# A change to a kernel

A Trainium2 kernel in Tile. Each change is traced through the code before it is run; then its result is given, and at the end why.

## The inputs

From the reference program:

~~~python
D_MODEL = 1024
BATCH = 1
SEQ = 512
DEPTH = 2
DEC_BATCH = 8
DEC_SEQ = 4
PAST_LEN = 2048
PAGE_SIZE = 128
N_HEADS = 16
HEAD_DIM = D_MODEL // N_HEADS
D_FF = 4 * D_MODEL
CONV_WIDTH = 31
N_A = DEPTH // 2
N_B = DEPTH - N_A
Q_BLOCK = 128
LN_EPS = 1e-5
DEEPNORM_ALPHA = (2.0 * DEPTH) ** 0.25
DEEPNORM_BETA = (8.0 * DEPTH) ** -0.25
BIAS_HI = -4.0
BIAS_LO = -9.0
kernel_name = 'yoco_conformer_stickbreaking_decoder_step'
~~~

The reference program's inputs, by name, type and shape:

~~~text
x_prompt: float32 [1, 512, 1024]
x_sample: float32 [8, 4, 1024]
c_prompt: float32 [1, 1024]
c_sample: float32 [8, 1024]
state_conv: float32 [1, 8, 30, 1024]
cache_k: float32 [160, 128, 16, 64]
cache_v: float32 [160, 128, 16, 64]
page_table: int32 [8, 16]
ada_w: float32 [2, 2, 1024, 3072]
ada_b: float32 [2, 2, 3072]
ln_g: float32 [2, 2, 1024]
ln_b: float32 [2, 2, 1024]
mlp_w1: float32 [2, 1024, 4096]
mlp_w2: float32 [2, 4096, 1024]
conv_pw1_w: float32 [1, 1024, 2048]
conv_pw1_b: float32 [1, 2048]
conv_dw_w: float32 [1, 31, 1024]
conv_dw_b: float32 [1, 1024]
conv_ln_g: float32 [1, 1024]
conv_ln_b: float32 [1, 1024]
conv_pw2_w: float32 [1, 1024, 1024]
w_kv: float32 [1024, 2048]
attn_wq: float32 [1, 1024, 1024]
attn_wo: float32 [1, 1024, 1024]
attn_bias: float32 [1, 16]
~~~

## The kernel

This version passes the check below. Parts that the changes do not touch are left out, as marked.

~~~python
import itertools
from contextlib import ExitStack
import concourse.bass as bass
import concourse.tile as tile
from concourse import mybir
from concourse._compat import with_exitstack
F32 = mybir.dt.float32
F32R = mybir.dt.float32r
BF16 = mybir.dt.bfloat16
I32 = mybir.dt.int32
AF = mybir.ActivationFunctionType
ALU = mybir.AluOpType
PSUM = bass.MemoryType.PSUM
DRAM = bass.MemoryType.DRAM
P = 128
D = 1024
KT = 8
T = 512
NS = 8
NQ = 4
ST = NS * NQ
FF = 4096
H = 16
HD = 64
CW = 31
NPG = 16
NPOOL = 160
DEC_COST = 7.0
CLK0 = -20.0
EARLY = 0
SMP_COST = 2.9
LAG = 3
H_CV = 0
H_0A = 0
H_0B = 0
H_1A = 1
A10_LATE = 1
DGB = 4
KTB = 2
STB = 3
LN_PRI = 100
CIN = 0
EIN = 4
CV_COST = 5.0
LN_COST = 16.0
DN_COST = 5.2
ML_COST = 2.6
AT_COST = 16.0
ALPHA = 4.0 ** 0.25
EPS = 1e-5
QSC = 0.125
NEG = -1e30
R_LNG = 12
R_LNB = 16
R_PWB = 20
R_DWB = 22
R_CG = 23
R_CB = 24
R_DW = 25
NR = 56
# ... lines 61 to 104 left out
):
# ... lines 106 to 109 left out
    vec = nc.vector
    dma = nc.sync.dma_start
    pdma = nc.gpsimd.dma_start
    def pool(stack, name, side=None, **kw):
        kw.setdefault("bufs", 1)
        return stack.enter_context(tc.tile_pool(name=name, side=side, **kw))
    base = pool(ctx, "base", "left")
    wp = pool(ctx, "wp", "left")
    pp = pool(ctx, "pp", "left")
    sp = pool(ctx, "sp", "right")
    ps = pool(ctx, "ps", space=PSUM)
    dr = pool(ctx, "dr", space=DRAM)
    done = set()
    def pm(name="pm"):
        return ps.tile([P, 512], F32, tag="pm", bufs=3, name=name)
    def aux(name="aux"):
        return ps.tile([P, 512], F32, tag="aux", bufs=4, name=name)
    def lnp(name):
        return ps.tile([P, 512], F32, tag="ln", bufs=1, name=name)
    def ring(name="ring"):
        return sp.tile([P, 2048], F32, tag="ring", bufs=4, name=name)
    def stmp(shape, name, tag="stmp", bufs=2, dt=F32):
        return sp.tile(shape, dt, tag=tag, bufs=bufs, name=name)
    def tmp(name="tmp"):
        return pp.tile([P, 512], F32, tag="tmp", bufs=4, name=name)
    def vtiles():
        return [pp.tile([P, T], F32, tag="v", bufs=KT, name="v") for _ in range(KT)]
# ... lines 137 to 140 left out
    crow = pl0.tile([32, D], F32, name="crow")
# ... lines 142 to 144 left out
    c1 = base.tile([P, C1_W], F32, name="c1")
# ... lines 146 to 150 left out
    identb = base.tile([P, P], BF16, name="identb")
    causalb = base.tile([P, P], BF16, name="causalb")
    vec.tensor_copy(identb, ident)
    vec.tensor_copy(causalb, c1[:, 224:352])
    ones32 = base.tile([P, 32], F32, name="ones32")
    vec.memset(ones32, 1.0 / D)
    onesm = base.tile([P, P], F32, name="onesm")
    vec.memset(onesm, 1.0)
    meanm = base.tile([P, P], F32, name="meanm")
    vec.memset(meanm, 1.0 / D)
    cmb = base.tile([P, P], F32, name="cmb")
    vec.memset(cmb, 1.0 / 32)
    first_blk = [ring("adaw").rearrange("p (k s c) -> p k s c", k=KT, s=2) for _ in range(4)]
    def ada_load(blk, kt):
        for o in range(2):
            src = ada_w[0, 0, :, o * D + kt * P : o * D + kt * P + P]
            dma(blk[:, :, o, :], src.rearrange("(k p) c -> p k c", p=P))
    ada_load(first_blk[0], 0)
    prow = pl0.tile([64, D], F32, name="prow")
# ... lines 170 to 177 left out
    xs_row = pl0.tile([32, D], F32, name="xs_row")
    pdma(xs_row, x_sample.rearrange("s q d -> (s q) d"))
    csig = pl0.tile([32, D], F32, name="csig")
# ... lines 181 to 184 left out
        for kt in range(1 + hf, 2 + 2 * hf):
            ada_load(first_blk[kt], kt)
    last_act = act(csig, crow, AF.Sigmoid)
    vec.tensor_tensor(csig, csig, crow, op=ALU.mult)
    cT = base.tile([P, KT, 32], F32, name="cT")
    pt = aux("pt_c")
# ... lines 191 to 193 left out
    prm = base.tile([P, NR, KT], F32, name="prm")
    aln = base.tile([P, 8, KT], F32, name="aln")
    def pcol(row, kt):
        return prm[:, row, kt : kt + 1]
    def ada_group(load, bias, name):
# ... lines 199 to 208 left out
        pt = aux("adat_" + name)
# ... lines 210 to 212 left out
        mod = base.tile([P, 16, 9], F32, name="mod_" + name)
# ... lines 214 to 219 left out
    def bias_cols(name, rows):
        b = base.tile([P, 2, KT], F32, name="bc_" + name)
        for i, r in enumerate(rows):
            vec.tensor_copy(b[:, i, :], prm[:, r, :])
        return b
    def ada_a(l, s):
        def load(blk, k):
            dma(blk, ada_w[l, s, k * P : k * P + P, 0 : 2 * D])
        nm = f"A{l}{s}"
        yield from ada_group(load, bias_cols(nm, (l * 6 + s * 3, l * 6 + s * 3 + 1)), nm)
        mod = mods[nm]
        shift, scale = mod[:, 0:8, :], mod[:, 8:16, :]
        a9 = base.tile([P, KT, 9], F32, name="a9_" + nm)
        b9 = base.tile([P, KT, 9], F32, name="b9_" + nm)
# ... lines 234 to 236 left out
        vec.scalar_tensor_tensor(a9, scale, 1.0, g, op0=ALU.add, op1=ALU.mult)
        vec.scalar_tensor_tensor(b9, scale, 1.0, b, op0=ALU.add, op1=ALU.mult)
        vec.tensor_tensor(b9, b9, shift, op=ALU.add)
        mods["ab" + nm] = (a9, b9)
        done.add("ab" + nm)
    def ada_b_(l):
        def load(blk, k):
            dma(blk.rearrange("p (s c) -> p s c", s=2),
                ada_w[l, :, k * P : k * P + P, 2 * D : 3 * D].rearrange("s p c -> p s c"))
        nm = f"B{l}"
        yield from ada_group(load, bias_cols(nm, (l * 6 + 2, l * 6 + 5)), nm)
        mod = mods[nm]
        vec.tensor_scalar_add(mod, mod, 1.0)
        done.add("g" + nm)
    def gate(l, s):
        return mods[f"B{l}"][:, 8 * s : 8 * s + 8, :]
    def wstage(src, k):
        st = wp.tile([P, 2048], F32, tag="stage", bufs=STB, name="stage")
        nc.scalar.dma_start(st.rearrange("p (k c) -> p k c", k=k), src.rearrange("(k p) c -> p k c", p=P))
        return st.rearrange("p (k c) -> p k c", k=k)
    def wsplit(st, c0, cw, wp=wp):
        k = st.shape[1]
        hi = wp.tile([P, k, cw], F32R, tag="whi", bufs=2, name="whi")
        lo = wp.tile([P, k, cw], F32R, tag="wlo", bufs=2, name="wlo")
        nc.scalar.copy(hi, st[:, :, c0 : c0 + cw])
        vec.tensor_tensor(lo, st[:, :, c0 : c0 + cw], hi.bitcast(F32), op=ALU.subtract)
        return hi, lo
    latest = []
    def mm3(out, whi, wlo, xh, xl, start, stop):
        mm(out, whi, xh, start=start, stop=False)
        mm(out, wlo, xh, start=False, stop=False)
        latest[:] = [mm(out, whi, xl, start=False, stop=stop)]
    def order(ins, after):
        tc.add_manual_dep(ins.ins, after.ins.name,
                          mybir.DependencyInfo(mybir.DependencyClass.NoSync, mybir.DependencyReason.DATA), reason="issue order")
        return ins
    def behind(ins):
        return order(ins, latest[0]) if latest else ins
    def split(src, hi, lo, hi_on_act=False):
        if hi_on_act:
            nc.scalar.copy(hi, src)
        else:
            vec.tensor_copy(hi, src)
        vec.tensor_tensor(lo, src, hi.bitcast(F32), op=ALU.subtract)
    def xtiles(tagp="x"):
        hi = [pp.tile([P, T], F32R, tag=tagp + "hi", bufs=KT, name=tagp + "hi") for _ in range(KT)]
        lo = [pp.tile([P, T], F32R, tag=tagp + "lo", bufs=KT, name=tagp + "lo") for _ in range(KT)]
        return hi, lo
    axd = [dr.tile([KT, P, T], F32, name=f"axd{i}") for i in range(2)]
    class Norm:
        def __init__(self, n=4, pl4=None, psum=None):
            self.n, self.psum = n, psum
            self.st = pp.tile([P, 4, KT, 6], F32, tag="bn", bufs=1, name="bn") if n == 4 else pl4.tile(
                [P, n, KT, 6], F32, tag="bn2", bufs=2, name="bn2")
        def add(self, v, k, ts=None, keep=None):
            blocks = range(self.n) if ts is None else range(ts.start // P, ts.stop // P)
            with tc.high_priority(LN_PRI):
                pt = (self.psum or lnp)("lnT")
                for i in blocks:
                    tr(pt[:, i * P : i * P + P], v[:, i * P : i * P + P], ident)
                for i in blocks:
                    vec.bn_stats(self.st[:, i, k, :], pt[:, i * P : i * P + P])
            if keep is not None:
                for i in blocks:
                    nc.scalar.copy(keep[i], pt[:, i * P : i * P + P])
        def aggregate(self, blocks):
            mv = pp.tile([P, 4, 2], F32, tag="mv", bufs=2, name="mv")
            for i in blocks:
                vec.bn_aggr(mv[:, i, :], self.st[:, i].rearrange("p a b -> p (a b)"))
            return mv
        def spread(self, cols, out):
            for i in range(cols.shape[1]):
                dg = pp.tile([P, P], F32, tag="dg", bufs=DGB, name="dg")
                if i % 2:
                    act(dg, ident, AF.Identity, 0.0, cols[:, i : i + 1])
                else:
                    vec.tensor_scalar_mul(dg, ident, cols[:, i : i + 1])
                mm(out[:, i * P : i * P + P], onesm, dg, start=True, stop=True)
        def bands(self, ts):
            b0, b1 = ts.start // P, ts.stop // P
            with tc.high_priority(LN_PRI):
                mv = self.aggregate(range(b0, b1))
                if b1 - b0 == 4:
                    mb, rb = lnp("mb"), pm("rb")
                else:
                    both = (lnp if b0 else pm)("mrb")
                    mb, rb = both[:, 0:256], both[:, 256:512]
                self.spread(mv[:, b0:b1, 0], mb)
                self.spread(rstd_of(mv[:, b0:b1, 1], b1 - b0), rb)
                return mb, rb
    ALL = slice(0, T)
    def parts(halves):
        return (slice(0, 256), slice(256, 512)) if halves else (ALL,)
    def in_turn(chain, ins):
        if chain:
            order(ins, chain[-1])
        chain.append(ins)
    def normed(t, bands, chain):
        mb, rb = bands
        in_turn(chain, vec.tensor_tensor(t, t, mb, op=ALU.subtract))
        in_turn(chain, vec.tensor_tensor(t, t, rb, op=ALU.mult))
    last_rstd = []
    def rstd_of(var, n):
# ... lines 340 to 344 left out
        vec.tensor_scalar(w.bitcast(I32), ve.bitcast(I32), 1, None, op0=ALU.logical_shift_right)
# ... lines 346 to 349 left out
            vec.tensor_tensor(w, w, vh, op=ALU.mult)
            last_rstd[:] = [vec.scalar_tensor_tensor(y, w, 1.5, y, op0=ALU.add, op1=ALU.mult)]
        return y
    def make_h(n, a_col, b_col, nrm=None, halves=False):
        hi, lo = xtiles()
        chain = []
        for ts in parts(halves):
            w = ts.stop - ts.start
            bands = nrm.bands(ts) if nrm else None
            hs = []
            for k in range(KT + LAG):
                if k < KT:
                    t = n[k][:, ts]
                    if bands:
                        normed(t, bands, chain)
                    act(hi[k][:, ts], t, AF.Identity, scale=a_col(k), bias=b_col(k))
                    h = tmp("h")[:, 0:w]
                    latest_act[:] = [act(h, t, AF.Identity, scale=a_col(k), bias=b_col(k))]
                    hs.append(h)
                if k >= LAG:
                    j = k - LAG
                    in_turn(chain, vec.tensor_tensor(lo[j][:, ts], hs[j], hi[j][:, ts].bitcast(F32), op=ALU.subtract))
        return hi, lo
    latest_act = []
    def make_ax(n, i, spill=None):
        for k in range(KT):
            t = n[k] if spill is None else tmp("axs")
            order(act(t, n[k], AF.Identity, scale=aln[:, i, k : k + 1], bias=aln[:, 4 + i, k : k + 1]), latest_act[0])
            if spill is not None:
                pdma(spill[k], t)
    def load_ax(i, k):
        t = tmp("axl")
        pdma(t, axd[i][k])
        return t
    def sbc(col):
        return col.unsqueeze(2).to_broadcast([P, KT, ST])
    def smod(t9):
        return t9[:, :, 0:8].unsqueeze(3).to_broadcast([P, KT, NS, NQ])
    def s4(t):
        return t.rearrange("p k (s q) -> p k s q", q=NQ)
    def sfm(name, tag, bufs=1):
        return sp.tile([P, KT, ST], F32, tag=tag, bufs=bufs, name=name)
    def s_ln(v, psum=aux):
        for step in range(2):
            src = v
            if step:
                src = sfm("ssq", "ssq")
                act(src, v, AF.Square)
            r = stmp([P, ST], "sred", tag="sred")
            vec.tensor_reduce(r, src.rearrange("p k t -> p t k"), axis=mybir.AxisListType.X, op=ALU.add)
            mp = psum("smp")
            mm(mp[:, 0:ST], meanm, r, start=True, stop=True)
            if step == 0:
                vec.tensor_tensor(v, v, mp[:, 0:ST].unsqueeze(1).to_broadcast([P, KT, ST]), op=ALU.subtract)
        y = rstd_of(mp[:, 0:ST], ST)
        vec.tensor_tensor(v, v, y.unsqueeze(1).to_broadcast([P, KT, ST]), op=ALU.mult)
    def s_mod(n, nm):
        a9, b9 = mods["ab" + nm]
        hT = sfm("hT", "hT", 2)
        vec.tensor_tensor(s4(hT), s4(n), smod(a9), op=ALU.mult)
        vec.tensor_tensor(s4(hT), s4(hT), smod(b9), op=ALU.add)
        return hT
    def s_resid(n, i):
        ax = sfm("sax", "sax")
        vec.tensor_tensor(ax, n, sbc(aln[:, i, :]), op=ALU.mult)
        vec.tensor_tensor(ax, ax, sbc(aln[:, 4 + i, :]), op=ALU.add)
        return ax
    def s_post(yT, ax, l, s):
        v = sfm("sv", "sv", 2)
        vec.tensor_tensor(s4(v), s4(yT), smod(gate(l, s)), op=ALU.mult)
        vec.tensor_tensor(v, v, ax, op=ALU.add)
        return v
    def s_dense_k2(hT, nk, src, fin):
        acc = aux("sd_acc")
        n = nk // 2
        for kk in range(n):
            blk = ring("sw")
            dma(blk.rearrange("p (k c) -> p k c", k=2), src(kk))
            for kp in range(2):
                for c in range(2):
                    g = 2 * kp + c
                    mm(acc[32 * g : 32 * g + 32, :], hT[:, kk * 2 + kp, :],
                       blk[:, kp * D + c * 512 : kp * D + c * 512 + 512],
                       start=(kk == 0), stop=(kk == n - 1), tile_position=(0, 32 * g))
            yield SMP_COST
        sb = stmp([P, 512], "sd_sb", tag="s512")
        nc.scalar.copy(sb, acc)
        fin(sb)
        yield 0.1
    def to_fm(sb, name):
        y = aux(name)
        yv = y[:, 0:256].rearrange("p (c t k) -> p c t k", c=2, t=4)
        for t in range(4):
            mm(yv[:, :, t, :], sb[:, t * P : t * P + P], sel2, start=True, stop=True)
        return y[:, 0:256].rearrange("p (k t) -> p k t", k=KT)
    def s_mlp(n, l):
        hT = s_mod(n, f"A{l}1")
        ax = s_resid(n, l * 2)
        s2 = ExitStack()
        h2 = pool(s2, "s2", "right").tile([P, 32, ST], F32, name="h2T")
        for half in range(2):
            acc = aux("w1_acc")
            for k in range(KT):
                blk = ring("sw1")
                dma(blk, mlp_w1[l, k * P : k * P + P, half * 2048 : half * 2048 + 2048])
                for j in range(4):
                    mm(acc[32 * j : 32 * j + 32, :], hT[:, k, :], blk[:, j * 512 : j * 512 + 512],
                       start=(k == 0), stop=(k == KT - 1), tile_position=(0, 32 * j))
                yield SMP_COST
            sb = stmp([P, 512], "w1_sb", tag="s512")
            act(sb, acc, AF.Relu)
            sb2 = stmp([P, 512], "w1_sb2", tag="s512")
            act(sb2, sb, AF.Square)
# ... lines 463 to 467 left out
        res = []
        def fin(sb):
            res.append(s_post(to_fm(sb, "w2_t"), ax, l, 1))
        yield from s_dense_k2(h2, 32, lambda kk: mlp_w2[l, kk * 256 : kk * 256 + 256, :].rearrange("(k p) c -> p k c", p=P), fin)
# ... lines 472 to 475 left out
    a00 = base.tile([P, KT, 9], F32, name="a00")
    b00 = base.tile([P, KT, 9], F32, name="b00")
# ... lines 478 to 495 left out
    def ada_first(kt):
        us = first_mod if kt == 0 else ada_mm(kt)
        vec.tensor_scalar(b00[:, kt, :], us[:, 0:9], pcol(0, kt), None, op0=ALU.add)
        vec.tensor_scalar(a00[:, kt, :], us[:, 32:41], pcol(1, kt), 1.0, op0=ALU.add, op1=ALU.add)
    first_mod = ada_mm(0)
    pt = aux("pt_p")
# ... lines 502 to 510 left out
    wtap = pl.tile([P, KT, 32], F32, name="wtap")
    p0.close()
    utail = pl.tile([P, KT, CW + 1], F32, name="utail")
    vec.memset(utail, 0.0)
    ud = dr.tile([KT, P, T + 32], F32, name="ud")
# ... lines 516 to 519 left out
    ubuf = [plu.tile([P, T], F32, tag="u", bufs=KT, name="u") for _ in range(KT)]
    for k in range(KT):
        pt = pm("xT")
# ... lines 523 to 532 left out
    vec.tensor_tensor(s4(s_h), s4(xsT), smod(a00), op=ALU.mult)
    vec.tensor_tensor(s4(s_h), s4(s_h), smod(b00), op=ALU.add)
# ... lines 535 to 543 left out
    sfull = sl.tile([P, KT, NS, CW + 3], F32, name="sfull")
    su = sfm("su", "su")
    y = vtiles()
    cnrm = Norm()
    raw = {}
    def conv_load(k):
        raw[k] = pld.tile([P, 4, T + 28], F32, tag="ur", bufs=2, name="ur")
        for j in range(4):
            pdma(raw[k][32 * j : 32 * j + 32], ud[k].rearrange("(g c) t -> c g t", g=4)[:, :, j : j + T + 28])
    def conv(k):
        wk = pld.tile([P, 32, 32], F32, tag="wk", bufs=2, name="wk")
        vec.tensor_tensor(wk, sel4.unsqueeze(1).to_broadcast([P, 32, 32]),
                          wtap[:, k, :].unsqueeze(2).to_broadcast([P, 32, 32]), op=ALU.mult)
        for ts in parts(H_CV and k == KT - 1):
# ... lines 558 to 568 left out
        pt = None
# ... lines 570 to 582 left out
    def sconv(c):
        for t in range(NQ):
            prod = stmp([P, 2, NS, CW], "sprod", tag="s512")
            for i in range(2):
                k = 2 * c + i
                vec.tensor_tensor(prod[:, i], sfull[:, k, :, t : t + CW],
                                  prm[:, R_DW : R_DW + CW, k].unsqueeze(1).to_broadcast([P, NS, CW]), op=ALU.mult)
            vec.tensor_reduce(s4(sy)[:, 2 * c : 2 * c + 2, :, t], prod, axis=mybir.AxisListType.X, op=ALU.add)
    def state_out():
        urow = ring("urow")[0:32, 0:D]
        for c in range(2):
            pt = aux("urow")
            for k in range(4):
                tr(pt[0:32, k * P : k * P + P], su[:, c * 4 + k, :], ident)
            vec.tensor_copy(urow[:, c * 512 : c * 512 + 512], pt[0:32, :])
        for s in range(NS):
            dma(new_conv_sample[0, s, CW - 1 - NQ : CW - 1, :], urow[s * NQ : s * NQ + NQ, :])
    early = itertools.chain(ada_b_(0), ada_a(0, 1), *[(ada_b_(1), ada_a(1, 1), ada_a(1, 0))[i] for i in range(EARLY)])
    for c in range(4):
# ... lines 602 to 632 left out
        if c == 0:
# ... lines 634 to 642 left out
            dwr, dwt = [pld.tile([P, D], F32, tag="wk", bufs=2, name=nm) for nm in ("dwr", "dwt")]
# ... lines 644 to 672 left out
    bq = base.tile([P, 8], F32, name="bq")
# ... lines 674 to 681 left out
    nbq = base.tile([P, 2], F32, name="nbq")
    nc.gpsimd.tensor_scalar_mul(nbq, bq[:, 4:6], -1.0)
    ptab = base.tile([1, NS * NPG], I32, name="ptab")
    pdma(ptab, page_table.rearrange("(o s) g -> o (s g)", o=1))
    bias_p = base.tile([P, 2 * H], F32, name="bias_p")
    pdma(bias_p[:, 0:H], attn_bias.to_broadcast([P, H]))
    nc.gpsimd.tensor_scalar_mul(bias_p[:, H:], bias_p[:, 0:H], -1.0)
    def sample():
# ... lines 690 to 695 left out
        vec.tensor_tensor(hT, hT, sy, op=ALU.mult)
# ... lines 697 to 700 left out
        res = []
        def fin(sb):
            res.append(s_post(to_fm(sb, "pw2_t"), s_ax, 0, 0))
        yield from s_dense_k2(hT, KT, lambda kk: conv_pw2_w[0, kk * 256 : kk * 256 + 256, :].rearrange("(k p) c -> p k c", p=P), fin)
# ... lines 705 to 710 left out
        ax = s_resid(n, 1)
# ... lines 712 to 717 left out
        qr = sq.tile([P, D], F32, name="qr")
        def finq(sb):
            part = [sq.tile([P, D], F32, tag="kt", bufs=KTB, name="qp") for _ in range(2)]
            for g in range(4):
                c = g % 2 * 512
                vec.transpose(part[g // 2][0:32, c : c + 512], sb[32 * g : 32 * g + 32, :])
            vec.tensor_tensor(qr[0:32, :], part[0][0:32, :], part[1][0:32, :], op=ALU.add)
            for a in range(1, 4):
                vec.tensor_copy(qr[32 * a : 32 * a + 32, :], qr[0:32, :])
# ... lines 727 to 742 left out
        c2 = sq.tile([P, C2_W], F32, name="c2")
        dma(c2, c2_d)
        kr = [sq.tile([P, 516], F32, tag="fx", bufs=2, name="kr") for _ in range(2)]
        nka = sq.tile([P, 512], F32, tag="z_s", bufs=2, name="nka")
        nkb, nkc = [sq.tile([P, 512], F32, tag="wT", bufs=2, name="nk") for _ in range(2)]
# ... lines 748 to 767 left out
        vec.tensor_tensor(znb, znb, nmask.unsqueeze(1).to_broadcast([P, 4, 32]), op=ALU.add)
        act(sn, znb, AF.Sigmoid)
        act(rn, znb, AF.Sigmoid, scale=-1.0)
# ... lines 771 to 774 left out
        pt = aux("wnT")
        tr(pt[:, 0:P], sn.rearrange("p a b -> p (a b)"), ident)
        vec.tensor_copy(wnT, pt[:, 0:P])
        oT = sp.tile([P, KT, ST], F32, tag="oT", bufs=1, name="oT")
# ... lines 779 to 792 left out
        f0 = nkc[:, 256:512].rearrange("p (s x) -> p s x", x=32)[:, :, 0:4].rearrange("p s (u h) -> p s u h", h=2)
        f0s = sq.tile([P, NS, 2, 2], F32, name="f0s")
        vec.tensor_tensor(f0s, f0, c2[:, 1292:1294].unsqueeze(1).unsqueeze(1).to_broadcast([P, NS, 2, 2]), op=ALU.max)
        f1 = sq.tile([P, NS, 2], F32, name="f1")
# ... lines 797 to 802 left out
        def page(s, i):
            def load():
                return nc.sync.value_load(ptab[0:1, s * NPG + i : s * NPG + i + 1], min_val=0, max_val=NPOOL - 1)
            if len(issued) < 8:
                return bass.ds(load(), 1)
            with tc.issue_after(issued[-8].ins):
                reg = load()
            return bass.ds(reg, 1)
        def dec_keys(s, f, st):
            if f == 0:
                qb = sq.tile([P, 2, 16, 8, NQ], F32, tag="qb", bufs=1, name="qb")
# ... lines 814 to 826 left out
            for u in range(2):
                rv = raw[u].rearrange("p (f c) -> p f c", f=4)
                for hh in range(2):
                    kt = sq.tile([P, 4, 256], F32, tag="kt", bufs=KTB, name="kt")
# ... lines 831 to 839 left out
        def dec_weights(s, st):
            zt = st["zt"]
            sfx, sz = [], []
            tm = sq.tile([P, 2, 4], F32, tag="tm", bufs=1, name="tm")
            for u in range(2):
                z_s = sq.tile([P, 512], F32, tag="z_s", bufs=2, name="z_s")
                act(z_s, zt[u], AF.Sigmoid, scale=QSC, bias=bq[:, 4 + u : 5 + u])
                fx = sq.tile([P, 516], F32, tag="fx", bufs=2, name="fx")
# ... lines 848 to 856 left out
            fm = sq.tile([P, 2, 4], F32, tag="fm", bufs=1, name="fm")
            vec.tensor_tensor(fm, fp[:, 0:8].rearrange("p (u a) -> p u a", u=2), le4.unsqueeze(1).to_broadcast([P, 2, 4]), op=ALU.max)
            fc = sq.tile([P, 2], F32, tag="fc", bufs=2, name="fc")
# ... lines 860 to 863 left out
            for u in range(2):
# ... lines 865 to 868 left out
                w = sq.tile([P, 4, 4, 32], F32, tag="wT", bufs=2, name="wT")
                nc.scalar.copy(w.rearrange("p f a m -> p (f a m)"), pt)
                st["wT"].append(w)
        def dec_values(s, f, st):
# ... lines 873 to 888 left out
            am = sq.tile([P, 512], F32, tag="z_s", bufs=2, name="am")
            vec.tensor_tensor(am, av, bmask, op=ALU.mult)
            for u in range(2):
# ... lines 892 to 895 left out
                vec.tensor_tensor(oT[:, 4 * u : 4 * u + 4, s * 4 : s * 4 + 4], oT[:, 4 * u : 4 * u + 4, s * 4 : s * 4 + 4],
                                  ot[:, 0:16].rearrange("p (k q) -> p k q", q=4), op=ALU.add)
        sts = [{} for _ in range(NS + 1)]
        for s in range(NS + 1):
            for f in range(4):
                if s < NS:
                    dec_keys(s, f, sts[s])
                    yield DEC_COST
                if s > 0:
                    dec_values(s - 1, f, sts[s - 1])
                    yield DEC_COST
            if s < NS:
                dec_weights(s, sts[s])
        s3.close()
        done.add("dec")
        s_state.update(oT=oT, ax=ax)
        if EARLY < 1:
            yield from ada_b_(1)
        if EARLY < 2:
            yield from ada_a(1, 1)
    class shared_sample:
        def __init__(self):
            self.y = sfm("sy1", "ssq")
            self.h2 = [None, None]
            self.acc = [None, None]
        def block(self, st, hT):
            acc = aux("ks")
            for r in range(2):
                for g in range(4):
                    k = 2 * g + r
                    mm(acc[32 * g : 32 * g + 32, 0:256], hT[:, k, :], st[:, k, :], start=(r == 0), stop=(r == 1),
                       tile_position=(0, 32 * g))
            sb = stmp([P, 256], "kssb", tag="s512")
            nc.scalar.copy(sb, acc[:, 0:256])
            us = aux("ksT")
            for i in range(2):
                mm(us[:, i * 32 : i * 32 + 32], sb[:, i * P : i * P + P], sel4, start=True, stop=True)
            return us[:, 0:64].rearrange("p (k t) -> p k t", k=2)
        def wo(self, c, st):
            vec.tensor_copy(self.y[:, 2 * c : 2 * c + 2, :], self.block(st, s_state["oT"]))
        def mid(self):
            n = s_post(self.y, s_state["ax"], 1, 0)
            s_ln(n)
            self.hT = s_mod(n, "A11")
            self.ax = s_resid(n, 2)
        def w1(self, fb, c, st):
            us = self.block(st, self.hT)
            r = stmp([P, 2, ST], "ksr", tag="sred")
            act(r, us, AF.Relu)
            if c == 0:
                self.h2 = stmp([P, 4, ST], "ksh2", tag="ksh2", bufs=1)
            act(self.h2[:, 2 * c : 2 * c + 2, :], r, AF.Square)
        def w2(self, fb, c, st):
            if fb == 0:
                self.acc[c] = aux("ksw2")
            for k in range(4):
                mm(self.acc[c][32 * k : 32 * k + 32, :], self.h2[:, k, :], st[:, k, :], start=(fb == 0), stop=(fb == 7),
                   tile_position=(0, 32 * k))
        def end(self):
            y = sfm("sy2", "ssq")
            for c in range(2):
                sb = stmp([P, 512], "ks2", tag="s512")
                nc.scalar.copy(sb, self.acc[c])
                us = lnp("ks2T")
                for i in range(4):
                    mm(us[:, i * 32 : i * 32 + 32], sb[:, i * P : i * P + P], sel4, start=True, stop=True)
                vec.tensor_copy(y[:, 4 * c : 4 * c + 4, :], us[:, 0:128].rearrange("p (k t) -> p k t", k=4))
            n = s_post(y, self.ax, 1, 1)
            s_ln(n, lnp)
            vec.tensor_tensor(n, n, sbc(prm[:, R_LNG + 3, :]), op=ALU.mult)
# ... lines 966 to 972 left out
            dma(y_sample.rearrange("s q d -> (s q) d"), yrow)
    s_state = {}
    def need(key):
        while key not in done:
            yield None
    def p_tiles(w, xh, xl, nk, ts=ALL):
        out = [pm("pd")[:, 0 : ts.stop - ts.start] for _ in w]
        for k in range(nk):
            for a, (hi, lo) in zip(out, w):
                mm3(a, hi[:, k, :], lo[:, k, :], xh[k][:, ts], xl[k][:, ts], k == 0, k == nk - 1)
        return out
    def p_pair(st, xh, xl, first=None, last=False):
        ws = [wsplit(st, i * P, P) for i in range(2)]
        if first is not None:
            for ts in parts(first):
                for i, a in enumerate(p_tiles(ws, xh, xl, KT, ts)):
                    yield i, a, ts
        else:
            for ts in parts(last):
                for i in range(2):
                    yield i, p_tiles(ws[i : i + 1], xh, xl, KT, ts)[0], ts
    def p_dense_out(w, xh, xl, fin, first=None, last=False, shared=None):
        for c in range(4):
            st = wstage(w[:, c * 256 : c * 256 + 256], KT)
            if shared:
                shared(c, st)
            for i, a, ts in p_pair(st, xh, xl, first if c == 0 else None, last and c == 3):
                fin(2 * c + i, a, ts)
                yield DN_COST * (ts.stop - ts.start) / T
    def p_mlp(hi, lo, v, l, fin, first, last, samp=None, tail=None):
        p2 = ExitStack()
        pl2 = pool(p2, "p2", "left")
        gt = gate(l, 1)
        for fb in range(8):
            h2 = []
            for c in range(2):
                f0 = fb * 512 + c * 256
                st = wstage(mlp_w1[l, :, f0 : f0 + 256], KT)
                if samp:
                    samp.w1(fb, c, st)
                sets = {}
                for i, a, ts in p_pair(st, hi, lo, first if fb == 0 and c == 0 else None):
                    if ts.start == 0:
                        sets[i] = [tmp("relu"), tmp("relu2"), pl2.tile([P, T], F32R, tag="h2h", bufs=4, name="h2h"),
                                   pl2.tile([P, T], F32R, tag="h2l", bufs=4, name="h2l")]
                        h2.append(sets[i][2:])
                    r, r2, h2h, h2l = [t[:, ts] for t in sets[i]]
                    act(r, a, AF.Relu)
                    act(r2, r, AF.Square)
                    split(r2, h2h, h2l, hi_on_act=True)
                    yield 2 * ML_COST * (ts.stop - ts.start) / T
            if fb == 7 and tail:
                yield from tail(v, h2, lambda c: wstage(mlp_w2[l, fb * 512 : fb * 512 + 512, c * 512 : c * 512 + 512], 4))
                break
            for c in range(2):
                st = wstage(mlp_w2[l, fb * 512 : fb * 512 + 512, c * 512 : c * 512 + 512], 4)
                if samp:
                    samp.w2(fb, c, st)
                ws = [wsplit(st, i * 256, 256) for i in range(2)]
                for ts in parts(last and fb == 7 and c):
                    for j in range(4):
                        kt = c * 4 + j
                        cols = slice(j % 2 * P, j % 2 * P + P)
                        w = [t[:, :, cols] for t in ws[j // 2]]
                        a = p_tiles([w], [h[0] for h in h2], [h[1] for h in h2], 4, ts)[0]
                        vec.scalar_tensor_tensor(v[kt][:, ts], a, gt[:, kt, 8:9], v[kt][:, ts], op0=ALU.mult, op1=ALU.add)
                        if fb == 7:
                            fin(v[kt], kt, ts)
                        yield ML_COST * (ts.stop - ts.start) / T
        p2.close()
    def prompt():
# ... lines 1044 to 1049 left out
            for k in range(4):
                tr(pt[0 : CW - 1, k * P : k * P + P], utail[:, c * 4 + k, 0 : CW - 1], ident)
            vec.tensor_copy(crow_[0 : CW - 1, c * 512 : c * 512 + 512], pt[0 : CW - 1, :])
        dma(new_conv_prompt[0, 0], crow_[0 : CW - 1, :])
        chi, clo = xtiles()
        chain = []
        for ts in parts(H_CV):
            bands = cnrm.bands(ts)
            zs = []
            for k in range(KT + LAG + 1):
                if k < KT:
                    t = y[k][:, ts]
                    normed(t, bands, chain)
                    sg = tmp("csg")[:, ts]
                    act(sg, t, AF.Sigmoid, scale=pcol(R_CG, k), bias=pcol(R_CB, k))
                    act(t, t, AF.Identity, scale=pcol(R_CG, k), bias=pcol(R_CB, k))
                    zs.append(sg)
                if LAG <= k < KT + LAG:
                    j = k - LAG
                    in_turn(chain, vec.tensor_tensor(y[j][:, ts], y[j][:, ts], zs[j], op=ALU.mult))
                    nc.scalar.copy(chi[j][:, ts], y[j][:, ts])
                if k > LAG:
                    j = k - LAG - 1
                    in_turn(chain, vec.tensor_tensor(clo[j][:, ts], y[j][:, ts], chi[j][:, ts].bitcast(F32), op=ALU.subtract))
        p1.close()
        done.add("p1")
        yield LN_COST
        yield from need("gB0")
        yield from need("abA01")
        v = vtiles()
        nrm = Norm()
        def resid(l, s, i):
            ax = {}
            def fin(kt, a, ts):
                if ts.start == 0:
                    ax[kt] = load_ax(i, kt)
                vec.scalar_tensor_tensor(v[kt][:, ts], a, gate(l, s)[:, kt, 8:9], ax[kt][:, ts], op0=ALU.mult, op1=ALU.add)
                nrm.add(v[kt], kt, ts)
            return fin
        yield from p_dense_out(conv_pw2_w[0], chi, clo, resid(0, 0, 0), first=H_CV, last=H_0A)
        a9, b9 = mods["abA01"]
        hl = make_h(v, lambda k: a9[:, k, 8:9], lambda k: b9[:, k, 8:9], nrm, H_0A)
        make_ax(v, 0)
        yield LN_COST
        nrm = Norm()
        yield from p_mlp(*hl, v, 0, nrm.add, H_0A, H_0B)
        xhi, xlo = make_h(v, lambda k: pcol(R_LNG + 1, k), lambda k: pcol(R_LNB + 1, k), nrm, H_0B)
        yield LN_COST
        p3 = ExitStack()
        pl3 = pool(p3, "p3", "left")
        make_ax(v, 1, axd[1])
        kd = dr.tile([KT, P, T], F32, name="kd")
        qd = dr.tile([KT, P, T], F32, name="qd")
        vd = dr.tile([T, D], F32, name="vd")
        nk_out = new_k_prompt[0].rearrange("(i p) h d -> p i (h d)", p=P)
        nv_out = new_v_prompt[0].rearrange("(i p) h d -> p i (h d)", p=P)
        vd_v = vd.rearrange("(i p) c -> p i c", p=P)
        kts = {}
        def fink(kt, a, ts):
            if ts.start == 0:
                kts[kt] = tmp("kT")
            t = kts[kt]
            nc.scalar.copy(t[:, ts], a)
            if ts.stop < T:
                return
            pdma(kd[kt], t)
            pt = aux("kn")
            for i in range(4):
                tr(pt[:, i * P : i * P + P], t[:, i * P : i * P + P], ident)
            kn = tmp("kn")
            nc.scalar.copy(kn, pt)
            pdma(nk_out[:, :, kt * P : kt * P + P], kn.rearrange("p (i c) -> p i c", i=4))
        yield from p_dense_out(w_kv[:, 0:D], xhi, xlo, fink, first=H_0B)
        for c in range(4):
            st = wstage(w_kv[:, D + c * 256 : D + c * 256 + 256], KT)
            ws = [wsplit(st[:, 4 * r : 4 * r + 4, :], 0, 256) for r in range(2)]
            for i2 in range(2):
                a = pm("pv")
                for ii in range(2):
                    i = i2 * 2 + ii
                    o = a[:, ii * 256 : ii * 256 + 256]
                    for k in range(KT):
                        whi, wlo = [w[:, k % 4, :] for w in ws[k // 4]]
                        xh, xl = xhi[k][:, i * P : i * P + P], xlo[k][:, i * P : i * P + P]
                        mm(o, xh, whi, start=(k == 0), stop=False)
                        mm(o, xl, whi, start=False, stop=False)
                        mm(o, xh, wlo, start=False, stop=(k == KT - 1))
                t = tmp("vN")
                nc.scalar.copy(t, a)
                tv = t.rearrange("p (i c) -> p i c", i=2)
                pdma(vd_v[:, 2 * i2 : 2 * i2 + 2, c * 256 : c * 256 + 256], tv)
                pdma(nv_out[:, 2 * i2 : 2 * i2 + 2, c * 256 : c * 256 + 256], tv)
                yield DN_COST
        yield from need("abA10")
        a10, b10 = mods["abA10"]
        hi, lo = make_h(v, lambda k: a10[:, k, 8:9], lambda k: b10[:, k, 8:9])
        def finq(kt, a, ts):
            t = tmp("qT")
            nc.scalar.copy(t, a)
            pdma(qd[kt], t)
        yield from p_dense_out(attn_wq[0], hi, lo, finq)
        ohi, olo = xtiles()
        for pr in range(KT):
            qT, kT, vN = [pp.tile([P, T], F32, tag="v", bufs=KT, name=nm) for nm in ("qT", "kTr", "vNr")]
            pdma(qT, qd[pr])
            pdma(kT, kd[pr])
            vN = vN.rearrange("p (i c) -> p i c", i=4)
            pdma(vN, vd_v[:, :, pr * P : pr * P + P])
            oP = aux("oP")
            for i in range(4):
                n = (i + 1) * P
                wts = []
                for hh in range(2):
# ... lines 1163 to 1166 left out
                    if i:
                        mm(z[:, 0 : i * P], qs, kT[r0 : r0 + 64, 0 : i * P], start=True, stop=True)
                    mm(z[:, i * P : n], identb, causalb, start=True, stop=False)
                    mm(z[:, i * P : n], qs, kT[r0 : r0 + 64, i * P : n], start=False, stop=True)
                    s = pl3.tile([P, T], F32, tag="as", bufs=3, name="as")
                    act(s[:, 0:n], z[:, 0:n], AF.Sigmoid, scale=QSC, bias=bias_p[:, h : h + 1])
                    fx = pl3.tile([P, T + 4], F32, tag="afx", bufs=3, name="afx")
                    act(fx[:, 0:n], z[:, 0:n], AF.Sigmoid, scale=-QSC, bias=bias_p[:, H + h : H + h + 1])
                    vec.memset(fx[:, n : n + 1], 1.0)
                    back = fx[:, 0:n][:, ::-1]
# ... lines 1177 to 1181 left out
                    w = pl3.tile([P, T], F32, tag="aw", bufs=2, name="aw")
                    vec.tensor_copy(w[:, 0:n], wt[:, 0:n])
                    wts.append(w)
                for kb in range(i + 1):
                    for hh in range(2):
                        h = 2 * pr + hh
                        mm(oP[hh * 64 : hh * 64 + 64, i * P : i * P + P], vN[:, kb, hh * HD : hh * HD + HD],
                           wts[hh][:, kb * P : kb * P + P], start=(kb == 0), stop=(kb == i), tile_position=(0, hh * 64))
            nc.scalar.copy(ohi[pr], oP)
            vec.tensor_tensor(olo[pr], oP, ohi[pr].bitcast(F32), op=ALU.subtract)
            yield AT_COST
        p3.close()
        yield from need("dec")
        yield from need("gB1")
        yield from need("abA11")
        samp = shared_sample()
        v = vtiles()
        nrm = Norm()
        yield from p_dense_out(attn_wo[0], ohi, olo, resid(1, 0, 1), last=H_1A, shared=samp.wo)
        a9, b9 = mods["abA11"]
        hl = make_h(v, lambda k: a9[:, k, 8:9], lambda k: b9[:, k, 8:9], nrm, H_1A)
        make_ax(v, 2)
        samp.mid()
        nrm = Norm()
        p4 = ExitStack()
        pl4 = pool(p4, "p4", "left")
        gb = pl4.tile([P, 2, D], F32, name="gb")
        pdma(gb[:, 0, :], ln_g[1, 1:2, :].to_broadcast([P, D]))
        pdma(gb[:, 1, :], ln_b[1, 1:2, :].to_broadcast([P, D]))
        def tail(v, h2, stage):
            gt = gate(1, 1)
            ws = []
            for c in range(2):
                st = stage(c)
                samp.w2(7, c, st)
                ws += [wsplit(st, i * 256, 256, pl4 if c else wp) for i in range(2)]
            samp.end()
            yt = [[pp.tile([P, T], F32, tag="xhi", bufs=KT, name="yt") for _ in range(2)] for _ in range(4)]
            for t0 in range(0, T, 256):
                ts = slice(t0, t0 + 256)
                nrm = Norm(2, pl4, aux)
                for kt in range(KT):
                    w = [t[:, :, kt % 2 * P : kt % 2 * P + P] for t in ws[kt // 2]]
                    a = p_tiles([w], [h[0] for h in h2], [h[1] for h in h2], 4, ts)[0]
                    vec.scalar_tensor_tensor(v[kt][:, ts], a[:, 0:256], gt[:, kt, 8:9], v[kt][:, ts], op0=ALU.mult, op1=ALU.add)
                    nrm.add(v[kt][:, ts], kt, None, [yt[t0 // P + i][kt // 4][:, kt % 4 * P : kt % 4 * P + P] for i in range(2)])
                    yield 1.3
                mv = nrm.aggregate(range(2))
                mean = mv[:, 0:2, 0]
                rstd = rstd_of(mv[:, 0:2, 1], 2)
                for i in range(2):
                    for c0 in (0, 512):
                        o = yt[t0 // P + i][c0 // 512]
                        order(vec.scalar_tensor_tensor(o, o, mean[:, i : i + 1], gb[:, 0, c0 : c0 + 512], op0=ALU.subtract,
                                                       op1=ALU.mult), last_rstd[0])
                        vec.scalar_tensor_tensor(o, o, rstd[:, i : i + 1], gb[:, 1, c0 : c0 + 512], op0=ALU.mult, op1=ALU.add)
                        dma(y_prompt[0, t0 + i * P : t0 + i * P + P, c0 : c0 + 512], o)
        yield from p_mlp(*hl, v, 1, None, H_1A, False, samp, tail)
        p4.close()
        done.add("prompt")
    gens = [sample(), prompt()]
    clock = [CLK0, 0.0]
    alive = [True, True]
    while any(alive):
        i = 0 if (alive[0] and (not alive[1] or clock[0] <= clock[1])) else 1
        try:
            cost = next(gens[i])
            if cost is None or cost == 0.0:
                clock[i] = max(clock[i], clock[1 - i] + 0.01) if alive[1 - i] else clock[i]
                if not alive[1 - i] and cost is None:
                    raise RuntimeError("stalled")
            else:
                clock[i] += cost
        except StopIteration:
            alive[i] = False
_INS = ['x_prompt', 'x_sample', 'c_prompt', 'c_sample', 'state_conv', 'cache_k', 'cache_v', 'page_table',
        'ada_w', 'ada_b', 'ln_g', 'ln_b', 'mlp_w1', 'mlp_w2', 'conv_pw1_w', 'conv_pw1_b', 'conv_dw_w',
        'conv_dw_b', 'conv_ln_g', 'conv_ln_b', 'conv_pw2_w', 'w_kv', 'attn_wq', 'attn_wo', 'attn_bias']
_OUTS = [((1, 512, 1024), 'float32'), ((8, 4, 1024), 'float32'), ((1, 1, 30, 1024), 'float32'),
         ((1, 8, 30, 1024), 'float32'), ((1, 512, 16, 64), 'float32'), ((1, 512, 16, 64), 'float32'),
         ((8, 4, 16, 64), 'float32'), ((8, 4, 16, 64), 'float32')]
def kernel(**inputs):
    import numpy as _np
    import concourse.bacc as _bacc
    import concourse.tile as _tile
    from concourse import mybir as _mybir
    from concourse.bass_utils import run_bass_kernel_spmd as _run
    nc = _bacc.Bacc("TRN2", target_bir_lowering=False, num_devices=1)
    arrays, args = {}, []
    given = [(name, _np.ascontiguousarray(inputs[name])) for name in _INS]
    given += [(f"c{i + 1}", c) for i, c in enumerate(shape_consts())]
    for name, a in given:
        arrays[f"in_{name}_dram"] = a
        args.append(nc.dram_tensor(f"in_{name}_dram", a.shape, _mybir.dt.from_np(a.dtype), kind="ExternalInput").ap())
    for i, (shape, dtype) in enumerate(_OUTS):
        dt = _mybir.dt.from_np(_np.dtype(dtype))
        args.append(nc.dram_tensor(f"out_{i}_dram", shape, dt, kind="ExternalOutput").ap())
    with _tile.TileContext(nc, schedule_with_timeline_sim=True) as tc:
        yoco_step_kernel(tc, *args)
    r = _run(nc, [arrays], core_ids=[0])
    return tuple(r.results[0][f"out_{i}_dram"] for i in range(len(_OUTS)))
~~~

## The check

Each version is built for the chip and then run in the instruction-level simulator with its race detector on. The run must end, and the outputs must be finite and agree with the reference within bounds. A version can fail by a data race, a semaphore race, a deadlock, NaN or inf, wrong values, a read of memory that it has not written, or a refusal by the build. The simulator fills memory that was never written with NaN and refuses most reads of bytes that still belong to an earlier tile. Tile gives a tile its slot at its first write; tiles of one tag take their slots in the order in which the code first writes them, while other ready work may be reordered; a deadlock over slots is found when the kernel is built. The race detector takes semaphore waits and drains, with what follows from them, as order. Queue order serves between TensorE's matmuls and transposes, except in the row-tile case below; on another engine it does not order a compute instruction's write after an earlier compute instruction's read, whatever the distance. It also counts as data races, when nothing orders them, two engines on one PSUM bank and 32-partition quadrant, reads included; two matmuls from different row tiles of one tiling mode into one bank and quadrant; and two Pool instructions in which different Q7 cores both read or both write the same 16 partitions, the cores being counted from each operand's start partition. A wait on an engine's compute instruction covers its earlier compute instructions. Most reads of SBUF or PSUM bytes last written under another tensor's name are refused, padding included.

## Change 1, to the kernel above

~~~diff
--- before.py
+++ after.py
@@ -30,6 +30,7 @@
 EARLY = 0
 SMP_COST = 2.9
 LAG = 3
+HLAG = 2
 H_CV = 0
 H_0A = 0
 H_0B = 0
@@ -353,11 +354,12 @@
     def make_h(n, a_col, b_col, nrm=None, halves=False):
         hi, lo = xtiles()
         chain = []
-        for ts in parts(halves):
+        lag = HLAG if halves else LAG
+        def part(ts):
             w = ts.stop - ts.start
             bands = nrm.bands(ts) if nrm else None
             hs = []
-            for k in range(KT + LAG):
+            for k in range(KT + lag):
                 if k < KT:
                     t = n[k][:, ts]
                     if bands:
@@ -366,15 +368,25 @@
                     h = tmp("h")[:, 0:w]
                     latest_act[:] = [act(h, t, AF.Identity, scale=a_col(k), bias=b_col(k))]
                     hs.append(h)
-                if k >= LAG:
-                    j = k - LAG
+                if k >= lag:
+                    j = k - lag
                     in_turn(chain, vec.tensor_tensor(lo[j][:, ts], hs[j], hi[j][:, ts].bitcast(F32), op=ALU.subtract))
+            latest_sub[:] = chain[-1:]
+        first, *rest = parts(halves)
+        part(first)
+        pending.extend((part, ts) for ts in rest)
         return hi, lo
+    pending = []
+    def second_half():
+        while pending:
+            f, ts = pending.pop()
+            f(ts)
     latest_act = []
+    latest_sub = []
     def make_ax(n, i, spill=None):
         for k in range(KT):
             t = n[k] if spill is None else tmp("axs")
-            order(act(t, n[k], AF.Identity, scale=aln[:, i, k : k + 1], bias=aln[:, 4 + i, k : k + 1]), latest_act[0])
+            order(act(t, n[k], AF.Identity, scale=aln[:, i, k : k + 1], bias=aln[:, 4 + i, k : k + 1]), latest_act[-1])
             if spill is not None:
                 pdma(spill[k], t)
     def load_ax(i, k):
@@ -414,9 +426,11 @@
         vec.tensor_tensor(ax, n, sbc(aln[:, i, :]), op=ALU.mult)
         vec.tensor_tensor(ax, ax, sbc(aln[:, 4 + i, :]), op=ALU.add)
         return ax
-    def s_post(yT, ax, l, s):
+    def s_post(yT, ax, l, s, after=None):
         v = sfm("sv", "sv", 2)
-        vec.tensor_tensor(s4(v), s4(yT), smod(gate(l, s)), op=ALU.mult)
+        ins = vec.tensor_tensor(s4(v), s4(yT), smod(gate(l, s)), op=ALU.mult)
+        if after:
+            order(ins, after)
         vec.tensor_tensor(v, v, ax, op=ALU.add)
         return v
     def s_dense_k2(hT, nk, src, fin):
@@ -934,7 +948,7 @@
         def wo(self, c, st):
             vec.tensor_copy(self.y[:, 2 * c : 2 * c + 2, :], self.block(st, s_state["oT"]))
         def mid(self):
-            n = s_post(self.y, s_state["ax"], 1, 0)
+            n = s_post(self.y, s_state["ax"], 1, 0, latest_sub[0])
             s_ln(n)
             self.hT = s_mod(n, "A11")
             self.ax = s_resid(n, 2)
@@ -981,10 +995,12 @@
             for a, (hi, lo) in zip(out, w):
                 mm3(a, hi[:, k, :], lo[:, k, :], xh[k][:, ts], xl[k][:, ts], k == 0, k == nk - 1)
         return out
-    def p_pair(st, xh, xl, first=None, last=False):
-        ws = [wsplit(st, i * P, P) for i in range(2)]
+    def p_pair(st, xh, xl, first=None, last=False, wp=wp):
+        ws = [wsplit(st, i * P, P, wp) for i in range(2)]
         if first is not None:
             for ts in parts(first):
+                if ts.start:
+                    second_half()
                 for i, a in enumerate(p_tiles(ws, xh, xl, KT, ts)):
                     yield i, a, ts
         else:
@@ -999,28 +1015,48 @@
             for i, a, ts in p_pair(st, xh, xl, first if c == 0 else None, last and c == 3):
                 fin(2 * c + i, a, ts)
                 yield DN_COST * (ts.stop - ts.start) / T
-    def p_mlp(hi, lo, v, l, fin, first, last, samp=None, tail=None):
+    def p_mlp(hi, lo, v, l, fin, first, last, samp=None, tail=None, xp=None):
         p2 = ExitStack()
         pl2 = pool(p2, "p2", "left")
         gt = gate(l, 1)
         for fb in range(8):
-            h2 = []
-            for c in range(2):
-                f0 = fb * 512 + c * 256
-                st = wstage(mlp_w1[l, :, f0 : f0 + 256], KT)
-                if samp:
-                    samp.w1(fb, c, st)
-                sets = {}
-                for i, a, ts in p_pair(st, hi, lo, first if fb == 0 and c == 0 else None):
-                    if ts.start == 0:
-                        sets[i] = [tmp("relu"), tmp("relu2"), pl2.tile([P, T], F32R, tag="h2h", bufs=4, name="h2h"),
-                                   pl2.tile([P, T], F32R, tag="h2l", bufs=4, name="h2l")]
-                        h2.append(sets[i][2:])
-                    r, r2, h2h, h2l = [t[:, ts] for t in sets[i]]
-                    act(r, a, AF.Relu)
-                    act(r2, r, AF.Square)
-                    split(r2, h2h, h2l, hi_on_act=True)
-                    yield 2 * ML_COST * (ts.stop - ts.start) / T
+            h2 = [None] * 4
+            sets = {}
+            def relu(t, a, ts):
+                if ts.start == 0:
+                    sets[t] = [tmp("relu"), tmp("relu2"), pl2.tile([P, T], F32R, tag="h2h", bufs=4, name="h2h"),
+                               pl2.tile([P, T], F32R, tag="h2l", bufs=4, name="h2l")]
+                    h2[t] = sets[t][2:]
+                r, r2, h2h, h2l = [x[:, ts] for x in sets[t]]
+                latest_act[:] = [act(r, a, AF.Relu)]
+                act(r2, r, AF.Square)
+                split(r2, h2h, h2l, hi_on_act=True)
+                return 2 * ML_COST * (ts.stop - ts.start) / T
+            f0 = fb * 512
+            if fb == 0 and xp and first:
+                sts = [wstage(mlp_w1[l, :, f0 + c * 256 : f0 + c * 256 + 256], KT) for c in range(2)]
+                ws = [[wsplit(sts[c], i * P, P, wp if c else xp) for i in range(2)] for c in range(2)]
+                for ts in parts(True):
+                    if ts.start:
+                        second_half()
+                    for c in range(2):
+                        for i, a in enumerate(p_tiles(ws[c], hi, lo, KT, ts)):
+                            yield relu(2 * c + i, a, ts)
+                make_ax(v, 2 * l)
+                for c in range(2):
+                    samp.w1(fb, c, sts[c])
+            else:
+                for c in range(2):
+                    st = wstage(mlp_w1[l, :, f0 + c * 256 : f0 + c * 256 + 256], KT)
+                    start = fb == 0 and c == 0
+                    if samp and not start:
+                        samp.w1(fb, c, st)
+                    for i, a, ts in p_pair(st, hi, lo, first if start else None, wp=xp if start and xp else wp):
+                        yield relu(2 * c + i, a, ts)
+                    if start:
+                        make_ax(v, 2 * l)
+                        if samp:
+                            samp.w1(fb, c, st)
             if fb == 7 and tail:
                 yield from tail(v, h2, lambda c: wstage(mlp_w2[l, fb * 512 : fb * 512 + 512, c * 512 : c * 512 + 512], 4))
                 break
@@ -1053,7 +1089,7 @@
         dma(new_conv_prompt[0, 0], crow_[0 : CW - 1, :])
         chi, clo = xtiles()
         chain = []
-        for ts in parts(H_CV):
+        def conv_norm(ts):
             bands = cnrm.bands(ts)
             zs = []
             for k in range(KT + LAG + 1):
@@ -1071,6 +1107,9 @@
                 if k > LAG:
                     j = k - LAG - 1
                     in_turn(chain, vec.tensor_tensor(clo[j][:, ts], y[j][:, ts], chi[j][:, ts].bitcast(F32), op=ALU.subtract))
+        first, *rest = parts(H_CV)
+        conv_norm(first)
+        pending.extend((conv_norm, ts) for ts in rest)
         p1.close()
         done.add("p1")
         yield LN_COST
@@ -1089,7 +1128,6 @@
         yield from p_dense_out(conv_pw2_w[0], chi, clo, resid(0, 0, 0), first=H_CV, last=H_0A)
         a9, b9 = mods["abA01"]
         hl = make_h(v, lambda k: a9[:, k, 8:9], lambda k: b9[:, k, 8:9], nrm, H_0A)
-        make_ax(v, 0)
         yield LN_COST
         nrm = Norm()
         yield from p_mlp(*hl, v, 0, nrm.add, H_0A, H_0B)
@@ -1200,7 +1238,6 @@
         yield from p_dense_out(attn_wo[0], ohi, olo, resid(1, 0, 1), last=H_1A, shared=samp.wo)
         a9, b9 = mods["abA11"]
         hl = make_h(v, lambda k: a9[:, k, 8:9], lambda k: b9[:, k, 8:9], nrm, H_1A)
-        make_ax(v, 2)
         samp.mid()
         nrm = Norm()
         p4 = ExitStack()
@@ -1236,7 +1273,7 @@
                                                        op1=ALU.mult), last_rstd[0])
                         vec.scalar_tensor_tensor(o, o, rstd[:, i : i + 1], gb[:, 1, c0 : c0 + 512], op0=ALU.mult, op1=ALU.add)
                         dma(y_prompt[0, t0 + i * P : t0 + i * P + P, c0 : c0 + 512], o)
-        yield from p_mlp(*hl, v, 1, None, H_1A, False, samp, tail)
+        yield from p_mlp(*hl, v, 1, None, H_1A, False, samp, tail, pl4)
         p4.close()
         done.add("prompt")
     gens = [sample(), prompt()]
~~~

### Trace

1. The diff, hunk by hunk.
 - `HLAG = 2` is added.
 - `make_h`: the body becomes `part(ts)`. Only the first half is emitted, the rest goes to `pending`, and `latest_sub` is set. The tags touched include `tmp` (h), `xhi`/`xlo`, `ln` and `pm`.
 - `make_ax` orders on `latest_act[-1]`.
 - `s_post` takes `after`, and `mid` passes `latest_sub[0]`.
 - `p_pair` takes a `wp` pool and calls `second_half()` before a second half.
 - `p_mlp`: `relu` becomes a function over four sets. A new branch for `fb == 0 and xp and first` covers four column groups per half, and `make_ax` and `samp.w1` move later.
 - The conv norm is deferred in the same form; the `make_ax(v, 0)` and `make_ax(v, 2)` calls leave `prompt`; `pl4` is passed as `xp`.

2. Conv norm. With `H_CV = 0`, `parts(0)` returns `(ALL,)`, so `rest` is empty and `conv_norm(ALL)` runs at once. `chi`, `clo` and `y` are filled before `p1.close()`, as in the old order. Nothing remains in `pending`, and this hunk closes.

3. `make_h` for layer 0. `H_0A` and `H_0B` are 0, so `lag = LAG = 3` and only `ALL` is run. k runs 0..10, subtracts start at k=3 with j=0 and end at k=10 with j=7. `hs[j]` exists each time, because h of j was appended three trips earlier. At most 4 h tiles are live, with `bufs=4`, as before.

4. Layer 0 `p_mlp`. `xp` is None, so the `else` branch runs. At fb=0, c=0, `p_pair` gets `first=0`, so `parts(0)` gives one full-width pass. `relu(0, ...)` takes two `tmp` tiles and finishes with them in that call; `relu(1, ...)` takes two more. `ts.start` is 0 for each t, so `sets` and `h2` are filled for all four t. `make_ax(v, 0)` then rewrites `v` in place. Question: is `v` still needed in its normalised form? `make_h` made hi and lo from it already, and the `v[kt]` accumulation by `scalar_tensor_tensor` comes after in the code, so Tile's tracked dependencies keep the order. `latest_act[-1]` is a relu act that exists. This closes.

5. `mid`. `latest_sub[:] = chain[-1:]` is set by `part(first)` inside `make_h`, which is called before `samp.mid()`. The chain is non-empty because eight subtracts were appended. The order is a NoSync edge between two VectorE instructions, and the later one is emitted later, so no cycle arises from it.

6. Layer 1 `make_h`, `H_1A = 1`. `lag = 2`, and `part(slice(0, 256))` is run; `(part, slice(256, 512))` is left in `pending`. In the first half k goes 0..9, with at most 3 h tiles live of the four `tmp` slots. All eight h tiles are released by the subtracts of this half.

7. Weight pools in the new branch. `wsplit(sts[0], i*P, P, xp)` takes two `whi` and two `wlo` of [P, 8, 128], 4 KiB each per partition, in `pl4`. The tail already makes [P, 4, 256] tiles, also 4 KiB, of those tags in `pl4` with `bufs=2`. The tag sizes are unchanged, so there is no growth. c=1 uses `wp`, two of each. `sts` hold two of `STB = 3` stage slots until `samp.w1`. This closes.

8. PSUM. `p_tiles` opens two `pm` tiles per pair of three slots; each `a` is consumed by `act(r, a, AF.Relu)`. The second half's `bands` uses `lnp` because `b0` is 2, so `pm` is not needed there. No holding cycle arises from these.

9. The `tmp` tag in the new branch. Its slots are four: `sp`-independent `pp.tile([P, 512], F32, tag="tmp", bufs=4, ...)`. The lines are `sets[t] = [tmp("relu"), tmp("relu2"), ...]` when `ts.start == 0`, and `r, r2, h2h, h2l = [x[:, ts] for x in sets[t]]` in both halves. By hand:
 - half 0, t=0: relu0 and relu2_0 are first written, 2 slots.
 - half 0, t=1: relu1 and relu2_1, 4 slots in all.
 - half 0, t=2: relu_2 is the fifth tile and needs a slot.
 - half 0, t=3: seventh and eighth tiles.
 - half 1: `second_half()` makes eight more `tmp("h")`, then t=0..3 write columns 256:512 of the same relu tiles.
 Question: could a slot be free for the fifth? A tile is released after all its accessors. relu0 is accessed again by `act(r, a, AF.Relu)` with `ts = 256:512`, and so are relu2_0, relu1 and relu2_1. All four slots are held until half 1 of t=0.

10. Can half 1 of t=0 run ahead of the fifth tile? Its `a` comes from matmuls over `hi[k][:, 256:512]` and `lo[k][:, 256:512]`. Those `lo` bytes come from the second `part`, which reads `hs[j]`, new `tmp` tiles. Tiles of one tag are first written in code order, so h follows relu_2, relu2_2, relu_3 and relu2_3. Hence relu_2 waits for relu0's release, relu0's release waits for half-1 matmuls, these wait for h, and h waits behind relu_2. Even without the code order, h would find no slot once the four are held. The cycle is closed on every schedule.

11. Did the earlier version avoid this? It held two sets, exactly four `tmp` tiles, through the two halves of one `p_pair`, and its h tiles for both halves were emitted before any relu tile. So the constant 4 agreed with that code, and the disagreement here is new.

12. Is the branch taken? `p_mlp(*hl, v, 1, None, H_1A, False, samp, tail, pl4)` gives `first=1`, `xp=pl4`, and fb=0, so yes.

13. Other places. `h2h`/`h2l` have `bufs=4` for four tiles, which fits. `samp.w1` after both halves uses `aux` and the `hT` set by `mid`; it sits after the point already blocked. The left-out bodies (`rstd_of`, part of `end`) do not touch the `tmp` count as far as the printed lines show.

14. Weighing. The only fault met is the slot cycle on tag `tmp`, certain and found as the kernel is built; no space growth, race or value fault comes before it. The forecast is a deadlock over the four `tmp` slots in the layer-1 first block.

Verdict before the run: it deadlocks (chance of passing: 3 in 100).

### Result

The version deadlocked.

~~~text
DeadlockException: Deadlock detected!
Tile whi_12772 (needed by I-12774, InstTensorCopy from kernel.py::262) is waiting for a slot of tag 'whi' (without tag= or offset=, a tile's tag is its name) of pool 'wp' (bufs=2); all of that tag's slots are held by whi_12385, whi_12389.
Tile relu_12509 (needed by I-12513, InstActivation from kernel.py::1031) is waiting for a slot of tag 'tmp' of pool 'pp' (bufs=4); all of that tag's slots are held by relu2_12444, relu2_12452, relu_12443, relu_12451.
Tile pd_12607 (needed by I-12611, InstMatmult from kernel.py::267) is waiting for a slot of tag 'pm' of pool 'ps' (bufs=3); all of that tag's slots are held by pd_12459, pd_12460, pd_12606.
Tile stage_13001 (needed by I-13002, InstDMACopy from kernel.py::256) is waiting for a slot of tag 'stage' (without tag= or offset=, a tile's tag is its name) of pool 'wp' (bufs=3); all of that tag's slots are held by stage_12765, stage_12836, stage_12907.
If the tiles on a line above must be live at the same time, raise bufs= for their tag or give some of them another tag.
  line 1316, in kernel: with _tile.TileContext(nc, schedule_with_timeline_sim=True) as tc:
~~~

## Trying a fix

Steps 9 and 10 found this cycle: relu_12509 is step 9's fifth tile, and relu_12443, relu2_12444, relu_12451 and relu2_12452 are its four holders. The whi, pm and stage waits follow from it. Only h2h and h2l must span both halves; relu and relu2 are scratch within one call.

~~~diff
--- before.py
+++ after.py
@@ -1022,11 +1022,10 @@
         for fb in range(8):
             h2 = [None] * 4
-            sets = {}
             def relu(t, a, ts):
                 if ts.start == 0:
-                    sets[t] = [tmp("relu"), tmp("relu2"), pl2.tile([P, T], F32R, tag="h2h", bufs=4, name="h2h"),
-                               pl2.tile([P, T], F32R, tag="h2l", bufs=4, name="h2l")]
-                    h2[t] = sets[t][2:]
-                r, r2, h2h, h2l = [x[:, ts] for x in sets[t]]
+                    h2[t] = [pl2.tile([P, T], F32R, tag="h2h", bufs=4, name="h2h"),
+                             pl2.tile([P, T], F32R, tag="h2l", bufs=4, name="h2l")]
+                r, r2 = tmp("relu")[:, ts], tmp("relu2")[:, ts]
+                h2h, h2l = [x[:, ts] for x in h2[t]]
                 latest_act[:] = [act(r, a, AF.Relu)]
                 act(r2, r, AF.Square)
~~~

Each call now takes two tmp tiles and finishes with them in its own split, so the fifth tile waits only for half-0 work, and the h tiles follow. Each half reads only the columns it wrote. No tag gains a slot or bytes, and h2h and h2l stay at four. What remains is a fault hidden behind the deadlock, perhaps in the moved bands and sample work or in left-out lines; a pass is likelier. Chance of passing: 86 in 100.

The patched version passed the check.

The check found no second fault behind the deadlock; the patched version was not run on a chip. The patch cures the fault and keeps the two-half branch. With two scratch tiles per call, `bufs=4` lets at most two calls hold both of their scratch tiles at once. Raising `bufs` on `tmp` would be another place, but eight would leave no slot for the h tiles.

## Why change 1 failed

A tile keeps its slot until its last accessor, so what crosses from one half to the next, plus what must be live at the same time in between under the same tag, has to fit `bufs`. Before the change, `sets` was made anew for each `p_pair`, so 2 × 2 = 4 `tmp` tiles crossed, and `make_h` had already emitted both halves' h tiles. The new loop order removed the first protection, and the deferral through `pending` removed the second.

On a chip. The build stops while the instructions are being ordered, so no program exists and nothing reaches a chip.

The trace in hindsight. The forecast was right, and steps 9 and 10 decided it. The message names the waiter and the four holders on `tmp`; that the holders depend in turn on the waiter comes from the code. Step 8 cleared `pm` on its own. The result lists `pm` as blocked too, likely because the stalled relu calls never read their matmul results, so step 8's count stands. Step 11's comparison holds. Step 13 set aside left-out bodies, and the patched version passed without a change to them.

To carry over. When loops are reordered or work is deferred, count for each tag the tiles that must be live at once against `bufs`: those kept from one pass to the next, together with those that must be live between the passes.
